# A change to a kernel

A Trainium2 kernel in raw Bass. Each change is traced through the code before it is run; then its result is given, and at the end why.

## The inputs

From the reference program:

~~~python
D_MODEL = 1024
BATCH = 1
SEQ = 128
DEPTH = 1
DEC_BATCH = 1
DEC_SEQ = 512
PAST_LEN = 128
GRID_W = 64
BRANCH_WIDTH = 512
N_BRANCH = 3
A_DK = 128
A_DV = 128
A_HEADS = BRANCH_WIDTH // A_DV
A_CHUNK = 16
B_WIDTH = BRANCH_WIDTH
HY_BANDS = 16
HY_EMB = 1 + 2 * HY_BANDS
HY_FFN = 64
C_HEAD_DIM = 64
C_HEADS = BRANCH_WIDTH // C_HEAD_DIM
C_WIDTH = BRANCH_WIDTH
C_DECAY_LORA = 64
C_AAA_LORA = 64
C_GATE_LORA = 128
A_COLS = 3 * A_HEADS * A_DK + A_HEADS * A_DV + BRANCH_WIDTH
B_COLS = 3 * B_WIDTH
C_COLS = 3 * C_WIDTH + 2 * C_DECAY_LORA + 2 * C_AAA_LORA + C_GATE_LORA
IN_COLS = A_COLS + B_COLS + C_COLS + N_BRANCH * D_MODEL
P_HEADS = 8
P_NKEYS = 128
P_EXPERTS = P_NKEYS * P_NKEYS
P_TOPK = 16
P_KEY_DIM = 128
P_BLOCK = 128
EPS = 1e-6
RWKV_GN_EPS = 64e-5
kernel_name = 'hybrid_flow_prefix_trunk_step'
~~~

The reference program's inputs, by name, type and shape:

~~~text
x_prompt: float32 [1, 128, 1024]
x_sample: float32 [1, 512, 1024]
state_hgrn: float32 [1, 1, 2, 4, 128, 128]
state_rwkv: float32 [1, 1, 2, 8, 64, 64]
c: float32 [1, 1024]
c_ctx: float32 [1024]
w_ada: float32 [1, 1024, 6144]
b_ada: float32 [1, 6144]
norm1: float32 [1, 1024]
norm2: float32 [1, 1024]
w_in: float32 [1, 1024, 9088]
hgrn_lb_logits: float32 [2, 1, 512]
hgrn_norm: float32 [1, 128]
hy_conv_w: float32 [1, 3, 1536]
hy_conv_b: float32 [1, 1536]
hy_w1: float32 [1, 33, 64]
hy_b1: float32 [1, 64]
hy_freq1: float32 [1, 64]
hy_w2: float32 [1, 64, 64]
hy_b2: float32 [1, 64]
hy_freq2: float32 [1, 64]
hy_w3: float32 [1, 64, 1024]
hy_delta: float32 [1, 512]
hy_bias: float32 [1, 512]
rw_mu: float32 [1, 1920]
rw_w0: float32 [1, 2, 512]
rw_w2: float32 [1, 2, 64, 512]
rw_a0: float32 [1, 2, 512]
rw_a2: float32 [1, 2, 64, 512]
rw_g2: float32 [1, 128, 512]
rw_kk: float32 [1, 512]
rw_ka: float32 [1, 512]
rw_rk: float32 [1, 8, 64]
rw_ln_g: float32 [1, 512]
rw_ln_b: float32 [1, 512]
w_branch: float32 [1, 3, 512, 1024]
w_out: float32 [1, 1024, 1024]
p_wq: float32 [1, 1024, 1024]
p_key1: float32 [1, 128, 64]
p_key2: float32 [1, 128, 64]
p_u: float32 [1, 16384, 1024]
p_v: float32 [1, 16384, 1024]
final_norm: float32 [1024]
~~~

## The kernel

This version passes the check below. Parts that the changes do not touch are left out, as marked.

~~~python
import math
from contextlib import ExitStack
import numpy as np
import concourse.bass as bass
from concourse import mybir
F32 = mybir.dt.float32
I32 = mybir.dt.int32
U32 = mybir.dt.uint32
ALU = mybir.AluOpType
ACT = mybir.ActivationFunctionType
AX = mybir.AxisListType.X
P = 128
D = 1024
KD = D // P
LP, LS = 128, 512
T = LP + LS
NCH = T // P
HALF = T // 2
SEG = [(0, LP), (LP, T)]
# ... lines 20 to 24 left out
HD = 64
# ... lines 26 to 30 left out
HEADS_P, NKEYS, TOPK = 8, 128, 16
SLOTS = HEADS_P * TOPK
EPS = 1e-6
GN_EPS = 64e-5
# ... lines 35 to 39 left out
PCOL, _n = {}, 0
for _name, _w in PARAMS:
    PCOL[_name] = _n
# ... lines 43 to 46 left out
for _name, _w in CONSTS:
    CCOL[_name] = _n
    _n += _w
NCONST = _n
RESET_W = NCH * 129
EPSILONS = {"rms": EPS, "unit": 1e-12, "group": GN_EPS}
def rsqrt_log(K, out, x, scale, eps):
    col = list(EPSILONS).index(eps)
    return K.nc.scalar.activation(out, x, ACT.Ln, scale=scale, bias=K.eps[:, col:col + 1])
def rsqrt_exp(K, out):
    return K.nc.scalar.activation(out, out, ACT.Exp, scale=-0.5)
class Order:
    def __init__(self, sem):
        self.sem, self.n = sem, 0
    def link(self, eng, ins):
        ins.then_inc(self.sem, 1)
        self.n += 1
        eng.wait_ge(self.sem, self.n)
class Kern:
    def sem(self, name):
        self.taken.append(self.nc.alloc_semaphore(name))
        return self.taken[-1]
    def end_stage(self):
        self.nc.clear_and_free_semaphores(self.taken)
        self.nc.all_engine_barrier()
# ... lines 72 to 172 stand in the diff
                if n == 2:
                    for k in range(KD):
                        sp.wait_ge(scaled, k + 1)
                        sp.dma_start(A["out_y"][:, k], dst[:, k]).then_inc(stored, 16)
# ... lines 177 to 184 stand in the diff
                rsqrt_log(K, halves(rstd[:]), ps[:, :, 0:HALF], 1.0 / D, "rms").then_inc(log_done, 1)
                act.wait_ge(log_done, 1)
                rsqrt_exp(K, rstd[:]).then_inc(root_done, 1)
                if n < 2:
# ... lines 189 to 195 stand in the diff
                for k in range(KD):
                    pe.wait_ge(sq_done, k + 1)
                    for c in range(2):
                        last = nc.tensor.matmul(ps[:, c, 0:HALF], K.ones, sq[:, k, c * HALF:(c + 1) * HALF],
                                                start=(k == 0), stop=(k == KD - 1))
                last.then_inc(sum_done, 1)
            @block.vector
            def _(dve):
                dve.wait_ge(root_done, 1)
                for k in range(KD):
                    if n == 2:
                        pieces = [(0, T, K.par[:, PCOL["final"] + k:PCOL["final"] + k + 1])]
# ... lines 208 to 212 left out
                    ins.then_inc(scaled, 1)
class Projection:
    RING, BANKS = 4, 2
    def __init__(self, nc, ctx, K, A, name, tiles, array="w_in"):
        self.array = array
        self.nc, self.K, self.A, self.tiles = nc, K, A, tiles
        self.w = ctx.enter_context(nc.sbuf_tensor(name + "_w", [P, self.RING, KD, P], F32))
        self.ps = ctx.enter_context(nc.psum_tensor(name + "_ps", [P, self.BANKS, 2, 512], F32))
        self.w_in = [K.sem(f"{name}_w_in{i}") for i in range(self.RING)]
        self.proj_done = K.sem(name + "_proj_done")
        self.proj_taken = K.sem(name + "_proj_taken")
    def load(self, sp, i):
        if i >= self.RING:
            sp.wait_ge(self.proj_done, i - self.RING + 1)
        sp.dma_start(self.w[:, i % self.RING], self.A[self.array][self.tiles[i]]).then_inc(
            self.w_in[i % self.RING], 16)
    def mm(self, pe, i):
        nc = self.nc
        pe.wait_ge(self.w_in[i % self.RING], 16 * (i // self.RING + 1))
# ... lines 232 to 241 left out
def halves(ap):
    return ap.rearrange("p (c n) -> p c n", c=2)
# ... lines 244 to 246 left out
def hgrn_stage(nc, K, A):
    with ExitStack() as ctx:
        def sb(name, shape):
            return ctx.enter_context(nc.sbuf_tensor("hg_" + name, shape, F32))
        def sem(name):
            return K.sem("hg_" + name)
# ... lines 253 to 256 left out
        with ExitStack() as pctx:
# ... lines 258 to 262 left out
            with nc.Block() as block:
                @block.sync
                def _(sp):
                    for i in range(NT):
                        pr.load(sp, i)
                        if i == 3:
                            sp.dma_start(w_i[:], A["w_i"]).then_inc(wi_in, 16)
# ... lines 270 to 282 left out
                def _(act):
                    for i in range(NT):
                        act.wait_ge(pr.proj_done, i + 1)
                        if i < 4:
                            dst, fn = qT[:, i], ACT.Silu
                        elif i < 12:
                            dst, fn = fT[:, i - 4], ACT.Sigmoid
                        else:
                            dst, fn = gT[:, i - 12], ACT.Silu
                        nc.scalar.activation(halves(dst), pr.out(i), fn).then_inc(pr.proj_taken, 1)
                @block.vector
                def _(dve):
                    for c in range(NCH):
                        dve.wait_ge(i_done, c + 1)
                        nc.vector.tensor_copy(i_tok[:, c], ps_i[:, c % 2]).then_inc(i_taken, 1)
# ... lines 298 to 307 left out
        S = sb("S", [P, 3, DK])
        S_in = sb("S_in", [P, 8, DK])
        ps_s = ctx.enter_context(nc.psum_tensor("hg_pss", [P, 2, NL + 1, P], F32))
        ps_t = ctx.enter_context(nc.psum_tensor("hg_pst", [P, 1024], F32))
        ps_o = ctx.enter_context(nc.psum_tensor("hg_pso", [P, 512], F32))
        ps_d = ps_t[:, 6 * P:7 * P]
        ps_y = ctx.enter_context(nc.psum_tensor("hg_psy", [P, 512], F32))
# ... lines 315 to 326 left out
        with nc.Block() as block:
# ... lines 328 to 371 left out
            def _(pe):
# ... lines 373 to 402 left out
                def outputs(n):
# ... lines 404 to 423 left out
                    if not first:
                        k = n % NCH
                        if k == 1:
                            pe.wait_ge(s_in, 16)
                            src = S_in[:, g]
                        else:
                            pe.wait_ge(st_ready, 4 * g + k)
                            src = S[:, 1 + k % 2]
# ... lines 432 to 443 left out
            def _(dve):
# ... lines 445 to 447 left out
                def prepare(g):
# ... lines 449 to 478 left out
                    def to_ends():
                        zero = bc(cumv[:, :, 0:1], [P, NCH, P])
                        end = bc(cumv[:, :, 128:129], [P, NCH, P])
                        if d == 0:
                            nc.vector.tensor_tensor(E[:, b, NL], inc, zero, ALU.subtract)
                            nc.vector.tensor_tensor(E[:, b, NL + 1], end, inc, ALU.subtract).then_inc(dec_sub, 1)
                        else:
                            nc.vector.tensor_tensor(E[:, b, NL], end, exc, ALU.subtract)
                            nc.vector.tensor_tensor(E[:, b, NL + 1], exc, zero, ALU.subtract).then_inc(dec_sub, 1)
# ... lines 488 to 502 left out
                def chunk(n, meanwhile):
# ... lines 504 to 509 left out
                    if k != NCH - 1:
# ... lines 511 to 515 left out
                        else:
                            src = S_in[:, g] if k == 1 else S[:, 1 + k % 2]
# ... lines 518 to 543 left out
def head_norm_stage(nc, K, y, sums, scale, name, gate, tmp, ps):
    sq = tmp[:, 0:4 * T].rearrange("p (h t) -> p h t", h=4)
    sq_done, sum_done, log_done, root_done = (K.sem(name + x) for x in (
        "_sq_done", "_sum_done", "_log_done", "_root_done"))
    rstd = sq
    with nc.Block() as block:
        @block.scalar
        def _(act):
            for h in range(4):
                nc.scalar.activation(sq[:, h], y[:, h], ACT.Square).then_inc(sq_done, 1)
            for h in range(4):
                act.wait_ge(sum_done, h + 1)
                rsqrt_log(K, halves(rstd[:, h]), ps[:, h % 2, :, 0:HALF], scale, "rms").then_inc(log_done, 1)
            for h in range(4):
                act.wait_ge(log_done, h + 1)
                rsqrt_exp(K, rstd[:, h]).then_inc(root_done, 1)
        @block.tensor
        def _(pe):
            for h in range(4):
                pe.wait_ge(sq_done, h + 1)
                if h >= 2:
                    pe.wait_ge(log_done, h - 1)
                for c in range(2):
                    last = nc.tensor.matmul(ps[:, h % 2, c, 0:HALF], sums, sq[:, h, c * HALF:(c + 1) * HALF],
                                            start=True, stop=True)
                last.then_inc(sum_done, 1)
        @block.vector
        def _(dve):
            for h in range(4):
                dve.wait_ge(root_done, h + 1)
                K.dve.link(dve, nc.vector.scalar_tensor_tensor(
                    out=y[:, h], in0=y[:, h], scalar=K.par[:, PCOL["hgrn_norm"]:PCOL["hgrn_norm"] + 1],
                    in1=rstd[:, h], op0=ALU.mult, op1=ALU.mult))
                K.dve.link(dve, nc.vector.tensor_tensor(y[:, h], y[:, h], gate[:, h], ALU.mult))
# ... lines 578 to 580 left out
SEQ_OF = [[0], [1, 2, 3, 4]]
def sin_steps(nc, K, dve, x, n, bias, freq):
    magic, c1 = 1.5 * 2.0 ** 23, 6.28125
    c2 = 2.0 * math.pi - c1
    pi = 3.1415925
    link = lambda ins: K.dve.link(dve, ins)
# ... lines 587 to 589 left out
    link(nc.vector.scalar_tensor_tensor(out=x, in0=n, scalar=-c1, in1=x, op0=ALU.mult, op1=ALU.add))
    link(nc.vector.scalar_tensor_tensor(out=x, in0=n, scalar=-c2, in1=x, op0=ALU.mult, op1=ALU.add))
    return nc.vector.tensor_scalar(x, x, pi, -pi, ALU.min, ALU.max)
def hyena_stage(nc, K, A):
    with ExitStack() as ctx:
        def sb(name, shape):
            return ctx.enter_context(nc.sbuf_tensor("hy_" + name, shape, F32))
        def sem(name):
            return K.sem("hy_" + name)
        par = lambda name, i=0, rows=P: K.par[0:rows, PCOL[name] + i:PCOL[name] + i + 1]
        u = sb("u", [P, 12, PADW])
        z_tok = sb("z_tok", [P, NCH, W])
        with ExitStack() as c1:
# ... lines 603 to 608 stand in the diff
            with nc.Block() as block:
                @block.sync
# ... lines 611 to 620 stand in the diff
                            pe.wait_ge(zt_taken, c - 1)
                        for j in range(KW):
                            last = nc.tensor.transpose(ps_t[:, c % 2, j * P:(j + 1) * P],
                                                       u[:, 8 + j, tok0(c):tok0(c) + P], K.ident)
                        last.then_inc(zt_done, 1)
                @block.scalar
                def _(act):
                    act.wait_ge(zeroed, 1)
                    for i in range(12):
# ... lines 630 to 632 left out
                        if i < HY_AHEAD:
                            o, taken = halves(hyena_raw(K, i)), padded
                        else:
                            act.wait_ge(pr.proj_done, i - HY_AHEAD + 1)
                            o, taken = pr.out(i - HY_AHEAD), pr.proj_taken
# ... lines 638 to 643 stand in the diff
                @block.vector
                def _(dve):
                    link = lambda ins: K.dve.link(dve, ins)
                    nc.vector.memset(R[:], 0.0).then_inc(zeroed, 1)
                    for i in range(12):
# ... lines 649 to 652 left out
                        b, uo = i % 2, u[:, i, 1:PADW - 1]
                        link(nc.vector.tensor_scalar(uo, R[:, b, 1:PADW - 1], par("conv_w", 12 + i), par("conv_b", i),
                                                     ALU.mult, ALU.add))
                        link(nc.vector.scalar_tensor_tensor(out=uo, in0=R[:, b, 0:PADW - 2], scalar=par("conv_w", i),
# ... lines 657 to 662 stand in the diff
        fwd = sb("fwd", [P, 4, 2, LS])
        inv = sb("inv", [P, 4, 2, LS])
        fwd_p = sb("fwd_p", [P, 2, LP])
        inv_p = sb("inv_p", [P, 2, LP])
# ... lines 667 to 670 left out
        with ExitStack() as c1:
            def tb(name, shape):
                return c1.enter_context(nc.sbuf_tensor("hy_" + name, shape, F32))
# ... lines 674 to 683 left out
            with nc.Block() as block:
                @block.sync
                def _(sp):
                    for t, n in ((zf, "zf"), (w1, "hy_w1"), (w2, "hy_w2"), (w3, "hy_w3"), (dl, "delta")):
                        sp.dma_start(t[:], A[n]).then_inc(f_in, 16)
                    for t, n in ((fwd, "fwd"), (inv, "inv"), (fwd_p, "fwd_p"), (inv_p, "inv_p")):
                        sp.dma_start(t[:], A[n]).then_inc(tables_in, 16)
                    sp.wait_ge(tables_in, 64)
# ... lines 692 to 718 left out
                def _(act):
# ... lines 720 to 725 left out
                    for c in range(NCH):
# ... lines 727 to 729 left out
                        nc.scalar.activation(Et[:, c % 2], dl[:], ACT.Exp, scale=tn).then_inc(env, 1)
# ... lines 731 to 734 left out
                def _(dve):
                    link = lambda ins: K.dve.link(dve, ins)
                    for layer, f in enumerate((f1, f2)):
                        dve.wait_ge(ffn_mm, layer + 1)
                        link(nc.vector.tensor_copy(halves(f[:]), ps_f[0:FFN, :, 0:HALF]))
                        sin_steps(nc, K, dve, f[:], turns[:], par("b1" if layer == 0 else "b2", 0, FFN),
                                  par("freq1" if layer == 0 else "freq2", 0, FFN)).then_inc(ffn_arg, 1)
# ... lines 742 to 762 left out
        with ExitStack() as c1:
# ... lines 764 to 768 left out
            with nc.Block() as block:
                @block.tensor
                def _(pe):
                    for n, (q, f) in enumerate(tiles):
                        for ps, src, mm, taken in ((ps_k, None, k_mm, k_taken), (ps_z, z_tok, z_mm, z_taken)):
                            if n >= 2:
                                pe.wait_ge(taken, n - 1)
                            for s in range(2):
                                chunks = SEQ_OF[q]
# ... lines 778 to 786 left out
                    for j in range(KW):
                        for q in range(2):
                            if n >= 4:
                                pe.wait_ge(inv_taken, n - 3)
                            chunks = SEQ_OF[q]
# ... lines 792 to 802 left out
                def _(act):
                    for n, (q, f) in enumerate(tiles):
                        act.wait_ge(z_mm, n + 1)
                        nc.scalar.activation(Z[:, f], ps_z[:, n % 2], ACT.Copy).then_inc(z_taken, 1)
# ... lines 807 to 835 left out
LBT, MBR, LKT, MKR, LB = range(KINDS)
# ... lines 837 to 839 left out
class Uses:
    SLOTS = 3
    def __init__(self, K):
        self.sems = {"v": K.sem("rw_read_by_vector"), "s": K.sem("rw_read_by_scalar")}
        self.mm_done = K.sem("rw_mm_done")
        self.owner, self.value, self.index = [], [], {}
        self.count = {"v": 0, "s": 0}
    def add(self, key, owner):
        self.index[key] = len(self.owner)
        self.owner.append(owner)
        self.count[owner] += 1
        self.value.append(self.count[owner])
    def slot(self, key):
        return self.index[key] % self.SLOTS
    def wait_read(self, eng, key):
        n = self.index[key]
        eng.wait_ge(self.sems[self.owner[n]], self.value[n])
    def wait_free(self, pe, key):
        n = self.index[key] - self.SLOTS
        if n >= 0:
            pe.wait_ge(self.sems[self.owner[n]], self.value[n])
# ... lines 861 to 864 left out
def rwkv_stage(nc, K, A):
    with ExitStack() as ctx:
        def sb(name, shape):
            return ctx.enter_context(nc.sbuf_tensor("rw_" + name, shape, F32))
        def sem(name):
            return K.sem("rw_" + name)
        par = lambda name, i=0: K.par[:, PCOL[name] + i:PCOL[name] + i + 1]
# ... lines 872 to 877 left out
        with ExitStack() as c1:
# ... lines 879 to 883 left out
            with nc.Block() as block:
                @block.sync
                def _(sp):
                    for b in range(2):
                        sp.dma_start(A["y_scratch"][b], K.yT[b][:]).then_inc(y_out, 16)
                    for i in range(C_TILES):
                        pr.load(sp, i)
                        if i == 3:
                            for t, n in ((w2, "rw_w2"), (a2, "rw_a2")):
                                sp.dma_start(t[:], A[n]).then_inc(ld_in, 16)
                    sp.wait_ge(y_out, 32)
                @block.tensor
                def _(pe):
                    for i in range(C_TILES):
                        pr.mm(pe, i)
                @block.scalar
                def _(act):
                    act.wait_ge(zeroed, 1)
                    for i in range(C_TILES):
# ... lines 903 to 910 left out
                        nc.scalar.activation(gp[:, b, 1 + r0:9, 1:1 + GRID_W],
                                             o[:, 1].rearrange("p (r c) -> p r c", c=GRID_W),
                                             ACT.Copy).then_inc(pr.proj_taken, 1)
# ... lines 914 to 917 left out
                def _(dve):
# ... lines 919 to 921 left out
                    for i in range(C_TILES):
                        dve.wait_ge(pr.proj_taken, i + 1)
                        b = i % 2
                        dst = (rT, kT, vT)[i // 4][:, i % 4] if i < 12 else lo[:, i - 12]
# ... lines 926 to 931 left out
                        nc.vector.scalar_tensor_tensor(out=dp, in0=dp, scalar=0.5, in1=own_p, op0=ALU.mult,
                                                       op1=ALU.subtract)
                        link(nc.vector.tensor_tensor(ds, ds, sd, ALU.add))
                        link(nc.vector.scalar_tensor_tensor(out=ds, in0=ds, scalar=0.25, in1=own_s, op0=ALU.mult,
                                                            op1=ALU.subtract))
                        nc.vector.scalar_tensor_tensor(out=dp, in0=dp, scalar=par("mu", i), in1=own_p,
                                                       op0=ALU.mult, op1=ALU.add)
                        nc.vector.scalar_tensor_tensor(out=ds, in0=ds, scalar=par("mu", i), in1=own_s,
                                                       op0=ALU.mult, op1=ALU.add).then_inc(mixed, 1)
        with ExitStack() as c1:
# ... lines 942 to 950 stand in the diff
                        pe.wait_ge(sq_done, j + 1)
                        if j >= 2:
                            pe.wait_ge(ms_done, j - 1)
                        for c in range(2):
                            last = nc.tensor.matmul(ps[:, j % 2, c, 0:HALF], K.blk64,
                                                    sq[:, j, c * HALF:(c + 1) * HALF], start=True, stop=True)
                        last.then_inc(sum_done, 1)
                    for c in range(NCH):
                        if c >= 2:
                            pe.wait_ge(v_taken, c - 1)
                        for j in range(4):
# ... lines 962 to 967 stand in the diff
                        act.wait_ge(kk_done, j + 1)
                        nc.scalar.activation(sq[:, j], kk[:, j], ACT.Square).then_inc(sq_done, 1)
                    for j in range(4):
                        act.wait_ge(sum_done, j + 1)
                        rsqrt_log(K, halves(sq[:, j]), ps[:, j % 2, :, 0:HALF], 1.0, "unit").then_inc(ms_done, 1)
                    for j in range(4):
                        act.wait_ge(ms_done, j + 1)
                        rsqrt_exp(K, sq[:, j]).then_inc(root, 1)
# ... lines 976 to 981 stand in the diff
                    for j in range(4):
                        nc.vector.tensor_scalar(kk[:, j], kT[:, j], par("kk", j), None, ALU.mult).then_inc(kk_done, 1)
                    nc.vector.tensor_scalar(omka[:], K.par[:, PCOL["ka"]:PCOL["ka"] + 4], -1.0, 1.0, ALU.mult, ALU.add)
# ... lines 985 to 990 stand in the diff
            mask = wb("mask", [P, 2, KINDS, P])
            bmask = wb("bmask", [P, 4, P])
            reset, lf, cum = (wb(x, [P, RESET_W]) for x in ("reset", "lf", "cum"))
            rate = wb("rate", [P, NCH, P])
# ... lines 995 to 1012 left out
            c_in, s0_in, exps, exp_done, ops_ready, s_out, s_ready, pool_done, ends_used = (
                sem(x) for x in ("c_in", "s0_in", "exps", "exp_done", "ops_ready",
# ... lines 1015 to 1043 left out
            def chunks(key):
# ... lines 1045 to 1049 left out
            with nc.Block() as block:
                @block.sync
                def _(sp):
                    for t, n in ((mask, "rw_mask"), (bmask, "rw_bmask"), (reset, "reset")):
                        sp.dma_start(t[:], A[n]).then_inc(c_in, 16)
                    sp.dma_start(S0[:], A["state_rwkv"]).then_inc(s0_in, 16)
                    def gate_load(i):
                        if i >= 2:
                            sp.wait_ge(gate_mm, i - 1)
                        sp.dma_start(gate_w[:, i % 2], A["w_in"][GATES[i]]).then_inc(gate_w_in[i % 2], 16)
# ... lines 1060 to 1073 left out
                def _(pe):
                    pe.wait_ge(ld_in, 32)
                    pe.wait_ge(c_in, 48)
# ... lines 1077 to 1100 left out
                    def decays(w):
                        d, j = w // 4, w % 4
                        rows = slice(64 * d, 64 * d + 64)
# ... lines 1104 to 1111 left out
                    for w in range(8):
# ... lines 1113 to 1129 left out
                        mm = lambda l, r: (lambda o, c: nc.tensor.matmul(o, l[:, c], r[:, c], start=True, stop=True))
                        for name, owner, hh in STEPS:
                            key = (w, name, hh)
                            D, U, DD, UU, D4h, U4h, X, C = (x[:, hh] for x in (D_, U_, D2, U2, D4, U4, X_, C_))
# ... lines 1134 to 1223 left out
                    def take(key, dst):
                        use.wait_mm(act, key)
                        use.read(nc.scalar.activation(dst, chunks(key), ACT.Copy), key)
# ... lines 1227 to 1402 left out
                def _(sp):
                    sp.dma_start(g2[:], A["rw_g2"]).then_inc(ld_in, 16)
                    for b in range(2):
                        sp.dma_start(K.yT[b][:], A["y_scratch"][b]).then_inc(y_in, 16)
                    sp.wait_ge(y_in, 32)
# ... lines 1408 to 1431 left out
                def _(act):
                    for j in range(4):
                        act.wait_ge(gn["cent"], j + 1)
                        nc.scalar.activation(t1[:, j], y[:, j], ACT.Square).then_inc(gn["sq"], 1)
                        act.wait_ge(gn["var"], j + 1)
                        rsqrt_log(K, halves(t1[:, j]), ps[:, 1, :, 0:HALF], 1.0 / HD, "group").then_inc(
                            gn["log"], 1)
                        act.wait_ge(gn["log"], j + 1)
                        rsqrt_exp(K, t1[:, j]).then_inc(gn["root"], 1)
# ... lines 1441 to 1460 left out
def merge_stage(nc, K, A):
    with ExitStack() as ctx:
        def sb(name, shape):
            return ctx.enter_context(nc.sbuf_tensor("mg_" + name, shape, F32))
        def sem(name):
            return K.sem("mg_" + name)
        x2 = sb("x2", [P, KD, T])
        x_in = sem("x_in")
        with ExitStack() as c1:
            merged = c1.enter_context(nc.sbuf_tensor("mg_merged", [P, KD, T], F32))
# ... lines 1471 to 1518 left out
                def _(act):
                    for i in range(24):
                        act.wait_ge(g_in[i % 4], 16 * (i // 4 + 1))
                        nc.scalar.activation(gate[:, i % 4], gate[:, i % 4], ACT.Sigmoid).then_inc(gated, 1)
# ... lines 1523 to 1547 left out
def peer_stage(nc, K, A, x3):
    with ExitStack() as ctx:
        def sb(name, shape, dt=F32):
            return ctx.enter_context(nc.sbuf_tensor("pr_" + name, shape, dt))
        def sem(name):
            return K.sem("pr_" + name)
# ... lines 1554 to 1578 left out
        ps_y = ctx.enter_context(nc.psum_tensor("pr_psy", [P, 2, 2, 512], F32))
# ... lines 1580 to 1591 left out
        with nc.Block() as block:
            @block.sync
            def _(sp):
                for h in range(HEADS_P):
                    sp.dma_start(wq[:, h], A["p_wq"][h]).then_inc(wq_in[h], 16)
                sp.dma_start(keys[:], A["p_keys"]).then_inc(keys_in, 16)
                sp.wait_ge(prep_mm, 1)
                sp.dma_start(x3[:], A["x_scratch"]).then_inc(x_in, 16)
# ... lines 1600 to 1668 left out
                def turn(c, i, first):
                    g = i + c * TURNS
                    for r in range(RING):
                        pe.wait_ge(v_in[r], 16 * (g + 1))
                        pe.wait_ge(diag_done, g * RING + r + 1)
                        for a in range(2):
                            last = nc.tensor.matmul(ps_y[:, c % 2, a], diag[:, r], v_rows[:, r, a * 512:(a + 1) * 512],
                                                    start=(first and r == 0), stop=False, skip_group_check=True)
                        last.then_inc(v_used, 1)
# ... lines 1678 to 1703 left out
            def _(act):
                def take(c):
                    act.wait_ge(s_mm, 16 * (c + 1))
                    if c:
                        act.wait_ge(routed, parts_to(c - 1))
                    nc.scalar.activation(s[:], ps_s[:].rearrange("p a h n -> p (a h) n"), ACT.Copy).then_inc(s_taken, 1)
# ... lines 1710 to 1713 left out
                def turn(c, i, first):
# ... lines 1715 to 1730 left out
                def prep(n):
                    what, x = PREP[n]
                    act.wait_ge(prep_mm, n + 1)
                    if what == "q0":
                        dst, src = qT[:, :, 0:P].rearrange("p (a h) t -> p a h t", a=2), ps_y[:, n % 2].rearrange(
                            "p a (h t) -> p a h t", t=P)
                    elif what == "q":
                        dst, src = qT[:, x:x + 2, P:T], ps_y[:, n % 2]
                    else:
                        dst, src = h_tok[:, x].rearrange("p (a n) -> p a n", a=2), ps_y[:, n % 2]
# ... lines 1741 to 1759 left out
            def _(dve):
# ... lines 1761 to 1775 left out
                shape = lambda hs: [P, hs.stop - hs.start, TOPK, TOPK]
# ... lines 1777 to 1780 left out
                def rows_of(c, hs):
                    if c >= 3:
                        dve.wait_ge(w_done, (c - 2) * TURNS)
                    nc.vector.tensor_tensor(gate[:, c % 3, hs], best[:, hs], bc(best[:, hs, 0:1], shape(hs)[:3]),
                                            ALU.subtract).then_inc(arg_done, 1)
# ... lines 1786 to 1815 left out
                def gates(part):
                    c, h0, h1 = PARTS[part]
                    dve.wait_ge(exp_done, part + 1)
# ... lines 1819 to 1822 left out
                def turn(c, i, part=None):
# ... lines 1824 to 1840 left out
                def residual(c):
                    dve.wait_ge(x_in, 16)
# ... lines 1843 to 1872 left out
                with dve.Fori(1, TURNS) as i:
                    turn(NCH - 1, i)
                residual(NCH - 1)
                dve.wait_ge(added, NCH)
def final_stage(nc, K, A, x3):
    norm_stage(nc, K, A, 2, x3, x3, "nf")
def build(nc, A):
    with ExitStack() as ctx:
        K = Kern()
        def sb(name, shape, dt=F32):
            return ctx.enter_context(nc.sbuf_tensor(name, shape, dt))
        K.par = sb("par", [P, NPAR])
        K.con = sb("con", [P, NCONST])
        K.mod = sb("mod", [P, 48, 2])
# ... lines 1887 to 1903 stand in the diff
                hgrn_stage(nc, K, A)
                K.end_stage()
                hyena_stage(nc, K, A)
                K.end_stage()
# ... lines 1908 to 1911 left out
        with nc.sbuf_tensor("x3", [P, KD, T], F32) as x3:
# ... lines 1913 to 1918 left out
def host_consts():
    con = np.zeros((P, NCONST), np.float32)
# ... lines 1921 to 1941 left out
    for d, before in enumerate((r < c, r > c)):
# ... lines 1943 to 1964 left out
def layout(inputs):
    g = {k: np.asarray(v) for k, v in inputs.items()}
    con, hg, reset = host_consts()
    pad64 = lambda v: np.concatenate([np.asarray(v).reshape(64, 1), np.zeros((64, 1), np.float32)])
    par = np.concatenate([
        chan(g["b_ada"]), chan(g["norm1"]), chan(g["norm2"]), chan(g["final_norm"]), chan(g["hgrn_lb_logits"]),
# ... lines 1971 to 1973 left out
        pad64(g["hy_freq2"])], axis=1)
    x = np.concatenate([g["x_prompt"][0], g["x_sample"][0]])
    w_in = g["w_in"][0]
    tiles = w_in.reshape(KD, P, -1, P).transpose(2, 1, 0, 3)
# ... lines 1978 to 1984 stand in the diff
        "state_hgrn": g["state_hgrn"][0, 0].reshape(8, P, DK).transpose(1, 0, 2),
    }
    rw_mask, rw_bmask = rwkv_masks()
    fwd, inv = dft_tables(LS)
    fwd_p, inv_p = dft_tables(LP)
    a.update({
# ... lines 1991 to 1993 left out
        "w_branch": g["w_branch"][0].reshape(3, KW, P, KD, P).transpose(3, 0, 2, 1, 4).reshape(24, P, KW, P),
        "w_out": g["w_out"][0].reshape(KD, P, KD, P).transpose(2, 1, 0, 3),
        "p_wq": g["p_wq"][0].reshape(KD, P, HEADS_P, P).transpose(2, 1, 0, 3),
# ... lines 1997 to 2006 left out
def kernel(**inputs):
# ... lines 2008 to 2011 left out
    A = {k: nc.dram_tensor("in_" + k, v.shape, mybir.dt.from_np(v.dtype), kind="ExternalInput").ap()
         for k, v in arrays.items()}
    for k, s in OUTS.items():
        A[k] = nc.dram_tensor(k, s, F32, kind="ExternalOutput").ap()
    for k, s in SCRATCH.items():
        A[k] = nc.dram_tensor(k, s, F32, kind="Internal").ap()
# ... lines 2018 to 2023 left out
~~~

## The check

Each version is built for the chip and then run in the instruction-level simulator with its race detector on. The run must end, and the outputs must be finite and agree with the reference within bounds. A version can fail by a data race, a semaphore race, a deadlock, NaN or inf, wrong values, a read of memory that it has not written, or a refusal by the build. The simulator fills memory that was never written with NaN and refuses most reads of bytes that still belong to an earlier tile.

## Change 1, to the kernel above

~~~diff
--- before.py
+++ after.py
@@ -72,101 +72,159 @@
         self.taken = []
 def bc(ap, shape):
     return ap.broadcast_to(shape)
-def load_stage(nc, K, A):
-    CH = 8
-    CW = 6 * D // CH
-    CP = CW // 2
+class Modulation:
+    CW, PER = 512, 4
+    def __init__(self, nc, ctx, K, A, name, chunks, bufs):
+        self.nc, self.K, self.A, self.chunks, self.bufs = nc, K, A, chunks, bufs
+        self.w = ctx.enter_context(nc.sbuf_tensor(name + "_w", [P, bufs, KD, self.CW], F32))
+        self.rows = ctx.enter_context(nc.sbuf_tensor(name + "_rows", [2, 2, self.CW], F32))
+        self.ps_r = ctx.enter_context(nc.psum_tensor(name + "_psr", [2, self.CW], F32))
+        self.ps_t = ctx.enter_context(nc.psum_tensor(name + "_pst", [P, 512], F32))
+        self.w_in = [K.sem(f"{name}_w_in{i}") for i in range(bufs)]
+        self.used, self.row_taken, self.turned, self.mod_done = (K.sem(name + x) for x in (
+            "_used", "_row_taken", "_turned", "_mod_done"))
+    def load(self, sp, i):
+        if i >= self.bufs:
+            sp.wait_ge(self.used, i - self.bufs + 1)
+        sp.dma_start(self.w[:, i % self.bufs], self.A["w_ada"][self.chunks[i]]).then_inc(self.w_in[i % self.bufs], 16)
+    def mm(self, pe, i):
+        pe.wait_ge(self.w_in[i % self.bufs], 16 * (i // self.bufs + 1))
+        if i:
+            pe.wait_ge(self.row_taken, i)
+        for k in range(KD):
+            last = self.nc.tensor.matmul(self.ps_r[:], self.K.silu[:, 2 * k:2 * k + 2], self.w[:, i % self.bufs, k],
+                                         start=(k == 0), stop=(k == KD - 1))
+        last.then_inc(self.used, 1)
+    def take(self, act, i):
+        act.wait_ge(self.used, i + 1)
+        if i >= 2:
+            act.wait_ge(self.turned, i - 1)
+        self.nc.scalar.activation(self.rows[:, i % 2], self.ps_r[:], ACT.Copy).then_inc(self.row_taken, 1)
+    def turn(self, pe, i):
+        pe.wait_ge(self.row_taken, i + 1)
+        if i:
+            pe.wait_ge(self.mod_done, i)
+        for m in range(self.PER):
+            o = 2 * (i * self.PER + m)
+            last = self.nc.tensor.transpose(self.ps_t[:, o:o + 2], self.rows[:, i % 2, m * P:(m + 1) * P],
+                                            self.K.ident[0:2, 0:2])
+        last.then_inc(self.turned, 1)
+    def add(self, dve, i):
+        K, n = self.K, self.PER
+        dve.wait_ge(self.turned, i + 1)
+        m = self.chunks[i] * n
+        bias = K.par[:, PCOL["b_ada"] + m:PCOL["b_ada"] + m + n]
+        self.nc.vector.tensor_tensor(K.mod[:, m:m + n, :],
+                                     self.ps_t[:, 2 * n * i:2 * n * (i + 1)].rearrange("p (m s) -> p m s", s=2),
+                                     bc(bias.unsqueeze(2), [P, n, 2]), ALU.add).then_inc(self.mod_done, 1)
+    def gain(self, dve, n, part, name):
+        K = self.K
+        dve.wait_ge(self.mod_done, len(self.chunks))
+        g = K.par[:, PCOL[name]:PCOL[name] + KD]
+        K.dve.link(dve, self.nc.vector.scalar_tensor_tensor(
+            out=K.gain[:, n], in0=K.mod[:, part * KD:(part + 1) * KD, :], scalar=1.0,
+            in1=bc(g.unsqueeze(2), [P, KD, 2]), op0=ALU.add, op1=ALU.mult))
+ADA_START, ADA_CONV, ADA_KEYS = [0, 1, 2, 3], [4, 5, 6, 7], [8, 9, 10, 11]
+def start_stage(nc, K, A):
     with ExitStack() as ctx:
-        wt = ctx.enter_context(nc.sbuf_tensor("ada_w", [P, 3, KD * CW], F32))
-        cT = ctx.enter_context(nc.sbuf_tensor("ada_c", [P, KD * 2], F32))
-        sc = ctx.enter_context(nc.sbuf_tensor("ada_silu", [P, KD * 2], F32))
-        rows = ctx.enter_context(nc.sbuf_tensor("ada_rows", [2, 6 * D], F32))
-        ps_r = ctx.enter_context(nc.psum_tensor("ada_psr", [2, 4, 512], F32))
-        ps = ctx.enter_context(nc.psum_tensor("ada_ps", [P, 512], F32))
-        c_in, silu_done, ada_used, row_taken, turned, mod_done = (K.sem(x) for x in (
-            "c_in", "silu_done", "ada_used", "row_taken", "turned", "mod_done"))
-        w_in = [K.sem(f"ada_in{i}") for i in range(3)]
-        params_in = K.sem("params_in")
+        def sb(name, shape):
+            return ctx.enter_context(nc.sbuf_tensor("st_" + name, shape, F32))
+        def sem(name):
+            return K.sem("st_" + name)
+        xT, sq, rstd, cT = sb("xT", [P, KD, T]), sb("sq", [P, KD, T]), sb("rstd", [P, T]), sb("c", [P, KD * 2])
+        ps = ctx.enter_context(nc.psum_tensor("st_ps", [P, 2, 512], F32))
+        ada = Modulation(nc, ctx, K, A, "st_ada", ADA_START, 4)
+        c_in, params_in, x_in, silu_done, sq_done, sum_done, log_done, root_done, scaled, eps_done, lb_sub, lb_exp = (
+            sem(x) for x in ("c_in", "params_in", "x_in", "silu_done", "sq_done", "sum_done", "log_done", "root_done",
+                             "scaled", "eps_done", "lb_sub", "lb_exp"))
         with nc.Block() as block:
             @block.sync
             def _(sp):
                 sp.dma_start(cT[:], A["c"]).then_inc(c_in, 16)
-                for i in range(CH):
-                    if i == 3:
-                        sp.dma_start(K.par[:], A["params"]).then_inc(params_in, 16)
-                        sp.dma_start(K.con[:], A["consts"]).then_inc(params_in, 16)
-                    if i >= 3:
-                        sp.wait_ge(ada_used, 2 * (i - 2))
-                    sp.dma_start(wt[:, i % 3, :], A["w_ada"][i]).then_inc(w_in[i % 3], 16)
-                sp.wait_ge(params_in, 32)
+                ada.load(sp, 0)
+                sp.dma_start(K.par[:], A["params"]).then_inc(params_in, 16)
+                sp.dma_start(K.con[:], A["consts"]).then_inc(params_in, 16)
+                ada.load(sp, 1)
+                sp.dma_start(xT[:], A["x"]).then_inc(x_in, 16)
+                ada.load(sp, 2)
+                ada.load(sp, 3)
             @block.scalar
             def _(act):
                 act.wait_ge(c_in, 16)
-                nc.scalar.activation(sc[:], cT[:], ACT.Silu).then_inc(silu_done, 1)
-                for n in range(2 * CH):
-                    act.wait_ge(ada_used, n + 1)
-                    nc.scalar.activation(rows[:, n * CP:(n + 1) * CP], ps_r[:, n % 4, 0:CP],
-                                         ACT.Copy).then_inc(row_taken, 1)
+                nc.scalar.activation(K.silu[:], cT[:], ACT.Silu).then_inc(silu_done, 1)
+                for i in range(2):
+                    ada.take(act, i)
+                act.wait_ge(x_in, 16)
+                for k in range(KD):
+                    nc.scalar.activation(sq[:, k], xT[:, k], ACT.Square).then_inc(sq_done, 1)
+                act.wait_ge(sum_done, 1)
+                act.wait_ge(eps_done, 1)
+                rsqrt_log(K, halves(rstd[:]), ps[:, :, 0:HALF], 1.0 / D, "rms").then_inc(log_done, 1)
+                act.wait_ge(log_done, 1)
+                rsqrt_exp(K, rstd[:]).then_inc(root_done, 1)
+                act.wait_ge(lb_sub, 1)
+                nc.scalar.activation(K.lb[:, 1], K.lb[:, 0], ACT.Exp).then_inc(lb_exp, 1)
+                for i in range(2, 4):
+                    ada.take(act, i)
+                for k in range(KD):
+                    act.wait_ge(scaled, k + 1)
+                    for s, (a, b) in enumerate(SEG):
+                        nc.scalar.activation(K.hT[:, k, a:b], K.hT[:, k, a:b], ACT.Identity, bias=K.mod[:, k, s:s + 1])
             @block.tensor
             def _(pe):
                 pe.wait_ge(silu_done, 1)
-                for n in range(2 * CH):
-                    i = n // 2
-                    if n % 2 == 0:
-                        pe.wait_ge(w_in[i % 3], 16 * (i // 3 + 1))
-                    if n >= 4:
-                        pe.wait_ge(row_taken, n - 3)
-                    for k in range(KD):
-                        o = k * CW + (n % 2) * CP
-                        last = nc.tensor.matmul(ps_r[:, n % 4, 0:CP], sc[:, 2 * k:2 * k + 2], wt[:, i % 3, o:o + CP],
+                for i in range(2):
+                    ada.mm(pe, i)
+                pe.wait_ge(params_in, 32)
+                for i in range(2):
+                    ada.turn(pe, i)
+                for k in range(KD):
+                    pe.wait_ge(sq_done, k + 1)
+                    for c in range(2):
+                        last = nc.tensor.matmul(ps[:, c, 0:HALF], K.ones, sq[:, k, c * HALF:(c + 1) * HALF],
                                                 start=(k == 0), stop=(k == KD - 1))
-                    last.then_inc(ada_used, 1)
-                pe.wait_ge(params_in, 32)
-                pe.wait_ge(row_taken, 2 * CH)
-                for m in range(48):
-                    last = nc.tensor.transpose(ps[:, 2 * m:2 * m + 2], rows[:, m * P:(m + 1) * P], K.ident[0:2, 0:2])
-                last.then_inc(turned, 1)
+                last.then_inc(sum_done, 1)
+                ada.mm(pe, 2)
+                ada.mm(pe, 3)
+                for i in range(2, 4):
+                    ada.turn(pe, i)
             @block.vector
             def _(dve):
-                dve.wait_ge(turned, 1)
+                link = lambda ins: K.dve.link(dve, ins)
+                for i, value in enumerate(EPSILONS.values()):
+                    ins = nc.vector.memset(K.eps[:, i:i + 1], value)
+                ins.then_inc(eps_done, 1)
+                nc.vector.memset(K.lb[:, 2], 0.0)
                 dve.wait_ge(params_in, 32)
-                b = K.par[:, PCOL["b_ada"]:PCOL["b_ada"] + 48]
-                K.dve.link(dve, nc.vector.tensor_tensor(K.mod[:], ps[:, 0:96].rearrange("p (m s) -> p m s", s=2),
-                                                        bc(b.unsqueeze(2), [P, 48, 2]), ALU.add))
-                for n, part, name in ((0, 1, "norm1"), (1, 4, "norm2")):
-                    g = K.par[:, PCOL[name]:PCOL[name] + KD]
-                    K.dve.link(dve, nc.vector.scalar_tensor_tensor(
-                        out=K.gain[:, n], in0=K.mod[:, part * KD:(part + 1) * KD, :], scalar=1.0,
-                        in1=bc(g.unsqueeze(2), [P, KD, 2]), op0=ALU.add, op1=ALU.mult))
                 lg = K.par[:, PCOL["lb"]:PCOL["lb"] + 8]
-                K.dve.link(dve, nc.vector.tensor_tensor(K.lb[:, 0], lg, lg, ALU.subtract))
-                nc.vector.memset(K.lb[:, 2], 0.0).then_inc(mod_done, 1)
-                for i, value in enumerate(EPSILONS.values()):
-                    nc.vector.memset(K.eps[:, i:i + 1], value)
-        sm = [K.sem(f"lb_step{i}") for i in range(2)]
-        with nc.Block() as block:
-            @block.scalar
-            def _(act):
-                nc.scalar.activation(K.lb[:, 1], K.lb[:, 0], ACT.Exp).then_inc(sm[0], 1)
-            @block.vector
-            def _(dve):
-                dve.wait_ge(sm[0], 1)
-                K.dve.link(dve, nc.vector.reciprocal(K.lb[:, 0], K.lb[:, 1]))
-                K.dve.link(dve, nc.vector.tensor_tensor(K.lb[:, 1], K.lb[:, 1], K.lb[:, 0], ALU.mult))
-                K.dve.link(dve, nc.vector.tensor_tensor(K.lb[:, 0], K.lb[:, 1], K.lb[:, 1], ALU.subtract))
-                K.dve.link(dve, nc.vector.tensor_scalar(K.lb[:, 1], K.lb[:, 0], -1.0, 1.0, ALU.mult, ALU.add))
-def norm_stage(nc, K, A, n, src, dst, name, load=None, store=None):
+                nc.vector.tensor_tensor(K.lb[:, 0], lg, lg, ALU.subtract).then_inc(lb_sub, 1)
+                for i in range(2):
+                    ada.add(dve, i)
+                dve.wait_ge(lb_exp, 1)
+                link(nc.vector.reciprocal(K.lb[:, 0], K.lb[:, 1]))
+                link(nc.vector.tensor_tensor(K.lb[:, 1], K.lb[:, 1], K.lb[:, 0], ALU.mult))
+                link(nc.vector.tensor_tensor(K.lb[:, 0], K.lb[:, 1], K.lb[:, 1], ALU.subtract))
+                link(nc.vector.tensor_scalar(K.lb[:, 1], K.lb[:, 0], -1.0, 1.0, ALU.mult, ALU.add))
+                for i in range(2, 4):
+                    ada.add(dve, i)
+                ada.gain(dve, 0, 1, "norm1")
+                dve.wait_ge(root_done, 1)
+                for k in range(KD):
+                    for s, (a, b) in enumerate(SEG):
+                        ins = nc.vector.scalar_tensor_tensor(out=K.hT[:, k, a:b], in0=xT[:, k, a:b],
+                                                             scalar=K.gain[:, 0, k, s:s + 1], in1=rstd[:, a:b],
+                                                             op0=ALU.mult, op1=ALU.mult)
+                    ins.then_inc(scaled, 1)
+def norm_stage(nc, K, A, n, src, dst, name, store=None):
     with ExitStack() as ctx:
         sq = ctx.enter_context(nc.sbuf_tensor(name + "_sq", [P, KD, T], F32))
         rstd = ctx.enter_context(nc.sbuf_tensor(name + "_rstd", [P, T], F32))
         ps = ctx.enter_context(nc.psum_tensor(name + "_ps", [P, 2, 512], F32))
-        x_in, sq_done, sum_done, log_done, root_done, scaled, stored = (K.sem(name + x) for x in (
-            "_x_in", "_sq_done", "_sum_done", "_log_done", "_root_done", "_scaled", "_stored"))
+        sq_done, sum_done, log_done, root_done, scaled, stored = (K.sem(name + x) for x in (
+            "_sq_done", "_sum_done", "_log_done", "_root_done", "_scaled", "_stored"))
         with nc.Block() as block:
             @block.sync
             def _(sp):
-                if load is not None:
-                    sp.dma_start(src[:], load).then_inc(x_in, 16)
                 if store is not None:
                     sp.dma_start(store, src[:]).then_inc(stored, 16)
                     sp.wait_ge(stored, 16)
@@ -177,8 +235,6 @@
                     sp.wait_ge(stored, 16 * KD)
             @block.scalar
             def _(act):
-                if load is not None:
-                    act.wait_ge(x_in, 16)
                 for k in range(KD):
                     nc.scalar.activation(sq[:, k], src[:, k], ACT.Square).then_inc(sq_done, 1)
                 act.wait_ge(sum_done, 1)
@@ -189,7 +245,7 @@
                     for k in range(KD):
                         act.wait_ge(scaled, k + 1)
                         for s, (a, b) in enumerate(SEG):
-                            shift = K.mod[:, (0, 3)[n] * KD + k, s:s + 1]
+                            shift = K.mod[:, 3 * KD + k, s:s + 1]
                             nc.scalar.activation(dst[:, k, a:b], dst[:, k, a:b], ACT.Identity, bias=shift)
             @block.tensor
             def _(pe):
@@ -603,6 +659,7 @@
             pr = Projection(nc, c1, K, A, "hy", list(range(A_TILES + HY_AHEAD, A_TILES + B_TILES)))
             padded = sem("padded")
             R = c1.enter_context(nc.sbuf_tensor("hy_raw", [P, 2, PADW], F32))
+            ada = Modulation(nc, c1, K, A, "hy_ada1", ADA_CONV, len(ADA_CONV))
             ps_t = c1.enter_context(nc.psum_tensor("hy_pst", [P, 2, 512], F32))
             zeroed, conv, z_done, zt_done, zt_taken = (sem(x) for x in (
                 "zeroed", "conv", "z_done", "zt_done", "zt_taken"))
@@ -611,10 +668,17 @@
                 def _(sp):
                     for i in range(B_TILES - HY_AHEAD):
                         pr.load(sp, i)
+                    for i in range(len(ADA_CONV)):
+                        ada.load(sp, i)
                 @block.tensor
                 def _(pe):
                     for i in range(B_TILES - HY_AHEAD):
                         pr.mm(pe, i)
+                    for i in range(len(ADA_CONV)):
+                        ada.mm(pe, i)
+                        if i:
+                            ada.turn(pe, i - 1)
+                    ada.turn(pe, len(ADA_CONV) - 1)
                     pe.wait_ge(z_done, 1)
                     for c in range(NCH):
                         if c >= 2:
@@ -638,6 +702,8 @@
                         nc.scalar.activation(R[:, b, 1:1 + LP], o[:, 0, 0:LP], ACT.Copy)
                         nc.scalar.activation(R[:, b, 2 + LP:2 + HALF], o[:, 0, LP:HALF], ACT.Copy)
                         nc.scalar.activation(R[:, b, 2 + HALF:2 + T], o[:, 1], ACT.Copy).then_inc(taken, 1)
+                        if i >= 8:
+                            ada.take(act, i - 8)
                     for c in range(NCH):
                         act.wait_ge(zt_done, c + 1)
                         nc.scalar.activation(z_tok[:, c], ps_t[:, c % 2], ACT.Copy).then_inc(zt_taken, 1)
@@ -657,6 +723,8 @@
                                                             in1=uo, op0=ALU.mult, op1=ALU.add))
                         nc.vector.scalar_tensor_tensor(out=uo, in0=R[:, b, 2:PADW], scalar=par("conv_w", 24 + i),
                                                        in1=uo, op0=ALU.mult, op1=ALU.add).then_inc(conv, 1)
+                    for i in range(len(ADA_CONV)):
+                        ada.add(dve, i)
                     dve.wait_ge(conv, 12)
                     nc.vector.tensor_tensor(u[:, 8:12, 1:PADW - 1], u[:, 8:12, 1:PADW - 1], u[:, 4:8, 1:PADW - 1],
                                             ALU.mult).then_inc(z_done, 1)
@@ -942,9 +1010,14 @@
             sq = c1.enter_context(nc.sbuf_tensor("rw_sq", [P, 4, T], F32))
             ps = c1.enter_context(nc.psum_tensor("rw_ps0", [P, 2, 2, 512], F32))
             ps_t = c1.enter_context(nc.psum_tensor("rw_pst", [P, 2, 512], F32))
+            ada = Modulation(nc, c1, K, A, "rw_ada", ADA_KEYS, len(ADA_KEYS))
             kk_done, sq_done, sum_done, ms_done, root, v_done, v_taken = (sem(x) for x in (
                 "kk_done", "sq_done", "sum_done", "ms_done", "root", "v_done", "v_taken"))
             with nc.Block() as block:
+                @block.sync
+                def _(sp):
+                    for i in range(len(ADA_KEYS)):
+                        ada.load(sp, i)
                 @block.tensor
                 def _(pe):
                     for j in range(4):
@@ -962,6 +1035,10 @@
                             last = nc.tensor.transpose(ps_t[:, c % 2, j * P:(j + 1) * P],
                                                        vT[:, j, c * P:(c + 1) * P], K.ident)
                         last.then_inc(v_done, 1)
+                    for i in range(len(ADA_KEYS)):
+                        ada.mm(pe, i)
+                    for i in range(len(ADA_KEYS)):
+                        ada.turn(pe, i)
                 @block.scalar
                 def _(act):
                     for j in range(4):
@@ -976,6 +1053,8 @@
                     for c in range(NCH):
                         act.wait_ge(v_done, c + 1)
                         nc.scalar.activation(v_tok[:, c], ps_t[:, c % 2], ACT.Copy).then_inc(v_taken, 1)
+                    for i in range(len(ADA_KEYS)):
+                        ada.take(act, i)
                 @block.vector
                 def _(dve):
                     link = lambda ins: K.dve.link(dve, ins)
@@ -985,6 +1064,9 @@
                     for j in range(4):
                         dve.wait_ge(root, j + 1)
                         link(nc.vector.tensor_tensor(kk[:, j], kk[:, j], sq[:, j], ALU.mult))
+                    for i in range(len(ADA_KEYS)):
+                        ada.add(dve, i)
+                    ada.gain(dve, 1, 4, "norm2")
         with ExitStack() as c1:
             def wb(name, shape):
                 return c1.enter_context(nc.sbuf_tensor("rw_" + name, shape, F32))
@@ -1887,17 +1969,15 @@
         K.gain = sb("gain", [P, 2, KD, 2])
         K.lb = sb("lb", [P, 3, 8])
         K.eps = sb("eps", [P, len(EPSILONS)])
+        K.silu = sb("silu", [P, KD * 2])
         K.hT = sb("hT", [P, KD, T])
         K.nc, K.taken = nc, []
         K.dve = Order(nc.alloc_semaphore("dve_order"))
         K.ident = K.con[:, CCOL["ident"]:CCOL["ident"] + P]
         K.ones = K.con[:, CCOL["ones"]:CCOL["ones"] + P]
         K.blk64 = K.con[:, CCOL["blk64"]:CCOL["blk64"] + P]
-        load_stage(nc, K, A)
+        start_stage(nc, K, A)
         K.end_stage()
-        with ExitStack() as c2:
-            K.xT = c2.enter_context(nc.sbuf_tensor("xT", [P, KD, T], F32))
-            norm_stage(nc, K, A, 0, K.xT, K.hT, "n1", load=A["x"])
         with ExitStack() as c2:
             K.yT = [c2.enter_context(nc.sbuf_tensor(f"yT{b}", [P, 4, T], F32)) for b in range(3)]
             with nc.sbuf_tensor("raw", [P, HY_AHEAD - 8, T], F32) as K.raw:
@@ -1978,7 +2058,7 @@
     a = {
         "params": par, "consts": con, "hg_mask": hg, "reset": reset,
         "c": np.stack([g["c_ctx"], g["c"][0]], 1).reshape(KD, P, 2).transpose(1, 0, 2).reshape(P, 16),
-        "w_ada": g["w_ada"][0].reshape(KD, P, 8, 768).transpose(2, 1, 0, 3).reshape(8, P, KD * 768),
+        "w_ada": g["w_ada"][0].reshape(KD, P, 12, 512).transpose(2, 1, 0, 3),
         "x": x.T.reshape(KD, P, T).transpose(1, 0, 2),
         "w_in": tiles,
         "w_i": w_in[:, 1536:2048].reshape(KD, P, W).transpose(1, 0, 2),
~~~

### Trace

1. Hunks in order, without judgement.
 - Hunk 1 replaces `load_stage` by a class `Modulation`. It holds SBUF `w` [P, bufs, 8, 512] and `rows` [2, 2, 512], PSUM `ps_r` [2, 512] and `ps_t` [P, 512] at one bank each, and semaphores `w_in[]`, `used`, `row_taken`, `turned`, `mod_done`. It also adds `start_stage`, which merges the parameter load, chunks 0–3, the first norm and the `lb` steps; `norm_stage` loses `load`.
 - Hunks 2 and 3 drop the `x_in` wait and fix the shift at `3 * KD + k`.
 - Hunks 4 to 7 add chunks 4–7 to the hyena projection block on SP, PE, ACT and DVE.
 - Hunks 8 to 11 add chunks 8–11 and the `norm2` gain to the second rwkv block, with a new SP body.
 - Hunk 12 adds `K.silu` and calls `start_stage`. Hunk 13 reshapes `w_ada` to 12 chunks of 512.

2. The protocol of `Modulation`, per index i.
 - `mm(i)` waits `w_in`, then `if i: pe.wait_ge(self.row_taken, i)`, writes the single bank `ps_r` and raises `used` to i+1.
 - `take(i)` waits `used` ≥ i+1 and, `if i >= 2`, `act.wait_ge(self.turned, i - 1)`; it writes `rows[:, i % 2]` and raises `row_taken` to i+1.
 - `turn(i)` waits `row_taken` ≥ i+1 and, for i > 0, `mod_done` ≥ i; it raises `turned` to i+1.
 - `add(i)` waits `turned` ≥ i+1 and raises `mod_done` to i+1.
 So the data hazards are covered: `ps_r` is rewritten only after the copy, `rows` slot 0 is rewritten by i=2 only after turn 0, and bank `ps_t` is not written while DVE reads it. The PSUM page of the Trainium skill makes guarding by bank the rule, and the `mod_done` wait does that. What remains is whether each stage's issue order satisfies these waits.

3. Data layout. `reshape(KD, P, 12, 512).transpose(2, 1, 0, 3)` gives [12, P, 8, 512], matching `w[:, slot]`. Chunk c gives columns m = 4c to 4c+3 of `mod`. Chunks 0–3 give 0–15, which holds part 0 (shift) and part 1 (`norm1` gain, 8:16). Chunks 4–7 give 16–31, with 24:32 the second shift. Chunks 8–11 give 32–47, with 32:40 for `norm2`. In `turn`, `o` runs over 8i to 8i+6, and `add` reads 8i to 8i+8. The indices agree.

4. `start_stage`, queue by queue. PE runs mm0, mm1, turn0, turn1, the norm sums, mm2, mm3, turn2, turn3.
 - mm1 needs `row_taken` 1 from take0. turn1 needs `mod_done` 1 from add0, which DVE reaches after `params_in` and the `lb` subtract. take0 and take1 need no `turned`.
 - ACT then squares `xT`, waits `sum_done` and `eps_done`, makes `rstd`, waits `lb_sub` (issued early on DVE) and raises `lb_exp`.
 - mm2 needs `row_taken` 2, already there. mm3 needs `row_taken` 3 from take2, which needs `used` 3 and `turned` 1; turn0 ran earlier on PE, so it is met. take3 needs `turned` 2, from turn1, also earlier.
 - DVE's add2 waits `turned` 3, from turn2, which needs `mod_done` 2. All met.
 This stage runs through, precisely because two turns stand between mm1 and mm2.

5. Are its new reads written first? `K.eps` is filled before `eps_done`. DVE's read of `xT` follows `root_done`, whose chain goes back through `log_done`, `sum_done` and `sq_done` to ACT's `x_in` wait. ACT reads `K.mod` after `scaled`, which DVE raises after waiting `mod_done` 4 in `gain`. PE waits `params_in` 32 before `ident` and `ones`. `lb[:, 0]` is overwritten only after `lb_exp`. These orders hold.

6. Hyena. PE after the projections: mm0, mm1, turn0, mm2, turn1, mm3, turn2, turn3. ACT: take0 to take3 after raw tiles 8 to 11.
 - take2 at tile 10 needs `used` 3 and `turned` 1: mm2 and turn0 precede turn1, so both arrive.
 - turn1 needs `mod_done` 1 from add0, which DVE issues after its twelfth convolution; ACT's raw copy of tile 11 precedes take3, so DVE gets there.
 - take3 then needs `used` 4 and `turned` 2, both after turn1. No cycle among these lines.
 - Does take0 at tile 8 wait on a PE that still waits for projection tiles taken later? That depends on `HY_AHEAD` and on the left-out body of `Projection.mm`; not shown.
 - PSUM: 4 banks for `pr.ps`, 2 for `ps_t`, 2 new, 8 in all, which fits.

7. Rwkv, second block. PE's added lines are
 `for i in range(len(ADA_KEYS)): ada.mm(pe, i)` and then
 `for i in range(len(ADA_KEYS)): ada.turn(pe, i)`.
 All four mms are queued before any turn. ACT runs take0 to take3, and `rows` has two slots. By hand:
 - mm0 needs `w_in[0]` 16 and gives `used` 1. take0 gives `row_taken` 1.
 - mm1 needs `row_taken` 1 and gives `used` 2. take1 (i=1, no `turned` wait) gives `row_taken` 2.
 - mm2 needs `row_taken` 2 and gives `used` 3.
 - take2 has `used` 3, but i=2 also requires `turned` ≥ 1.
 - PE goes on to mm3, which requires `row_taken` ≥ 3. That value comes only from take2.
 - `turned` 1 comes only from turn0, which stands behind mm3 on PE.
 PE waits on ACT and ACT waits on PE.

8. Could anything else break that cycle? `turned` is incremented only in `turn`, and `row_taken` only in `take`; each `Modulation` allocates its semaphores with `K.sem(name + x)`, here under `rw_ada`, and `K.end_stage()` clears hyena's with `clear_and_free_semaphores` before rwkv, so no value carries over from hyena. Both waits sit on their engine's sequential stream, and PE's reordering, as the TensorE page of the Trainium skill states it, only pulls LDWEIGHTS ahead; it cannot carry turn0's transpose past mm3. DVE is stuck too: add0 waits `turned` 1. The cycle stands on every schedule and does not depend on DMA timing.

9. Remaining places. SP's four loads use four slots (`bufs` = 4), so they never wait. The printed PSUM there is 4 + 2 + 2 banks; lines 872 to 877 are left out, so an outer allocation cannot be counted. The SBUF total cannot be formed. The `gain` call for `norm2` would be right but is never reached.

10. Weighing. The certain fault is the cycle mm3 → take2 → turn0 → mm3 in rwkv, which blocks on any timing. The only earlier possibilities rest on unseen lines: space, and `HY_AHEAD` in hyena, where a failure would again be a hang. The start and hyena stages should complete as far as printed lines show, and the run is expected to stop in the second rwkv block with PE, ACT and DVE all waiting.

Verdict before the run: it deadlocks (chance of passing: 2 in 100).

### Result

The version deadlocked.

~~~text
DeadlockException: Deadlock detected!
simulate(): machine quiescent with 46 timeline(s) still parked — deadlock:
  core 0 I-4219: parked on SemWait { wait: SyncWait { sync_type: semaphore, id: 117, ant_name: Some("rw_ada_row_taken"), wait_mode: sem_ge_imm, wait_value: Some(3), wait_reg: None }, receive_overhead_ns: 29 }
  core 0 I-4292: parked on SemWait { wait: SyncWait { sync_type: semaphore, id: 118, ant_name: Some("rw_ada_turned"), wait_mode: sem_ge_imm, wait_value: Some(1), wait_reg: None }, receive_overhead_ns: 8 }
  core 0 I-4316: parked on SemWait { wait: SyncWait { sync_type: semaphore, id: 118, ant_name: Some("rw_ada_turned"), wait_mode: sem_ge_imm, wait_value: Some(1), wait_reg: None }, receive_overhead_ns: 7 }
[cut]
~~~

## Trying a fix

Step 7 found it: `rw_ada_row_taken` 3 is the wait of `ada.mm(pe, 3)`; the two `rw_ada_turned` 1 waits match `take(2)` and `add(0)`. The list is cut. A turn must precede mm3, as hyena's order provides; the start and hyena stages need no change.

~~~diff
--- before.py
+++ after.py
@@ -1038,6 +1038,7 @@
                     for i in range(len(ADA_KEYS)):
                         ada.mm(pe, i)
-                    for i in range(len(ADA_KEYS)):
-                        ada.turn(pe, i)
+                        if i:
+                            ada.turn(pe, i - 1)
+                    ada.turn(pe, len(ADA_KEYS) - 1)
                 @block.scalar
                 def _(act):
~~~

PE runs mm0, mm1, turn0, mm2, turn1, mm3, turn2, turn3. `take(2)` gets `turned` 1 before mm3 needs `row_taken` 3, and `take(3)` gets `turned` 2 from turn1. turn1 waits for `add(0)`, which DVE reaches after the `root` waits, all fed by earlier PE work. No tile, bank or count changes. The remaining risk is a fault in later stages that the deadlock hid, such as wrong values from the second gain. Chance of passing: 91 in 100.

The patched version passed the check.

The pass confirms that issuing turn0 before mm3 in the second rwkv block removes the deadlock, and that the stages behind it hold in this check; it was not run on a chip. The patch cures the fault: every wait and all the work of the change stay, and only PE's order differs. It adds no wait and gives up no part of the change. The start and hyena stages already place a turn early enough.

## Why change 1 failed

The rule comes from the code's own waits: with two slots in `rows` and one bank in `ps_r`, the turn of index i must stand on PE before the mm of index i + 3. Before the change, `load_stage` could run every matmul ahead of every transpose, because `rows` was [2, 6 * D], a place for each piece, and no copy waited for a transpose. A chip would hang too (not run): the debugging page of the Trainium skill names an unsatisfiable set of semaphore waits as a usual cause.

The trace in hindsight. Step 7 decided it, and step 8 closes the escapes rightly. Step 4's "precisely because two turns stand between mm1 and mm2" gives a false reason: take2 needs only `turned` 1, so one turn before mm3 is enough for it. The patched version puts turn0 alone between mm1 and mm2, and turn1 after mm2. Steps 6 and 9 left `HY_AHEAD`, the outer PSUM and the SBUF total open on left-out lines; the patched version, which differs from the failing one only in PE's loop, passed, so none of them fails this check.

To carry over. When a staged helper whose buffer has fewer slots than pieces is called in a new stage, write out each engine's issue order and check that the call that frees a slot stands before the first call that, through another engine, needs that slot freed.
